# A change to a kernel

A Trainium2 kernel in raw Bass. Each change is traced through the code before it is run; then its result is given, and at the end why.

## The inputs

From the reference program:

~~~python
D_MODEL = 1024
BATCH = 1
SEQ = 512
DEPTH = 1
GRID_W = 64
CTX_LEN = 256
N_FOURIER_GROUPS = 4
FOURIER_GROUP_DIM = 128
FOURIER_WIDTH = N_FOURIER_GROUPS * FOURIER_GROUP_DIM
DN_HEADS = 8
DN_HEAD_DIM = 128
DN_WIDTH = DN_HEADS * DN_HEAD_DIM
DN_CONV = 3
DN_CHUNK = 64
N_DIR = 2
N_BRANCH = 2
D_FF = 2816
FFN_CONV = 3
NORM_EPS = 1e-6
L2_EPS = 1e-6
OFF_F = 0
OFF_Q = OFF_F + FOURIER_WIDTH
OFF_K = OFF_Q + DN_WIDTH
OFF_V = OFF_K + DN_WIDTH
OFF_Z = OFF_V + DN_WIDTH
OFF_B = OFF_Z + DN_WIDTH
OFF_A = OFF_B + N_DIR * DN_HEADS
OFF_G = OFF_A + N_DIR * DN_HEADS
IN_WIDTH = OFF_G + N_BRANCH * D_MODEL
DEPTH_2 = 2
HEAD_DIM = 64
N_HEADS = D_MODEL // HEAD_DIM
INNER = N_HEADS * HEAD_DIM
ROT_DIM = HEAD_DIM // 4
ROPE_THETA = 500000.0
DSWA_GROUPS = ((128, 1), (512, 4), (2048, 16))
N_GROUPS = len(DSWA_GROUPS)
BLOCK = 128
N_MIXERS = 2
EPS = 1e-6
FOX_IN = 4 * INNER + N_HEADS
DSW_IN = 3 * N_GROUPS * INNER + INNER
_drawn_inputs = setup_inputs
def setup_inputs(seed=0):
    out = dict(first_inputs(seed))
    for name, value in second_inputs(seed + 1).items():
        if name != "x":
            out[name + "_2"] = value
    return out
def setup_inputs(seed=0):
    import zlib
    import numpy as np
    out = dict(_drawn_inputs(seed))
    spreads = {}
    factors = {'ctx': 4.86,
     'c_ctx': 8.0,
     'b_ada': 3.541,
     'norm_pre_mix': 6.587,
     'norm_post_mix': 8.0,
     'norm_pre_ffn': 7.285,
     'norm_post_ffn': 8.0,
     'dn_norm': 8.0,
     'norm_g_2': 8.0,
     'fox_q_norm_2': 8.0,
     'fox_k_norm_2': 8.0,
     'dsw_q_norm_2': 8.0,
     'dsw_k_norm_2': 8.0}
    for name, (base, spread) in spreads.items():
        noise = np.random.default_rng([zlib.crc32(name.encode()), seed]).standard_normal(out[name].shape)
        drawn = base * np.exp(spread * noise) if base else spread * noise
        out[name] = __import__('jax').numpy.asarray(drawn.astype(out[name].dtype))
    for name, factor in factors.items():
        out[name] = (out[name] * factor).astype(out[name].dtype)
    return out
~~~

## The kernel

This version passes the check below. Parts that the changes do not touch are left out, as marked.

~~~python
import math
from contextlib import ExitStack, contextmanager
import concourse.bass as bass
import numpy as np
from concourse import mybir
F32 = mybir.dt.float32
F32R = mybir.dt.float32r
I32 = mybir.dt.int32
ALU = mybir.AluOpType
ACT = mybir.ActivationFunctionType
AX = mybir.AxisListType.X
P = 128
SEQ, CTX, DM = 512, 256, 1024
TX, TC, TT = SEQ // P, CTX // P, (SEQ + CTX) // P
KT = DM // P
# ... lines 16 to 20 left out
NA, DA = 16, 64
NG = 3
# ... lines 23 to 31 left out
def constants():
# ... lines 33 to 61 left out
    hs = np.zeros((NA, NA // 2, P))
# ... lines 63 to 70 left out
def build(nc, d, out, dbg=None, upto=99, inject=None):
    es = ExitStack()
    nsem = [0]
    def sem(name):
        return es.enter_context(nc.semaphore(name))
    def sb(stack, name, shape, dt=F32):
        t = stack.enter_context(nc.sbuf_tensor(name, shape, dt))
        place[t.name] = nc.sbuf_base - 4 * int(np.prod(shape[1:]))
        return t
# ... lines 80 to 89 left out
    def rounded(t):
        if t.name not in aliases:
            aliases[t.name] = nc.alloc_sbuf_tensor_at(t.name + "_r", list(t.shape), F32R, offset=place[t.name])
        return aliases[t.name]
    class Link:
        def __init__(self, eng, s, start=0, turn=None, per=0):
            self.eng, self.s, self.n, self.turn, self.per, self.start = eng, s, start, turn, per, start
        def __call__(self, ins):
            ins.then_inc(self.s, 1)
            self.n += 1
            v = self.n if self.turn is None else self.turn * self.per + self.n
            self.eng.wait_ge(self.s, v)
        def end(self):
            assert self.turn is None or self.n - self.start == self.per, (self.n, self.start, self.per)
    class Ring:
        def __init__(self, buf):
            self.bufs, self.bufrs = [buf[:, j] for j in range(2)], [rounded(buf)[:, j] for j in range(2)]
            self.left = False
            self.ready = [sem(f"slab_ready{j}") for j in range(3)]
            self.used = [sem(f"slab_used{j}") for j in range(3)]
# ... lines 110 to 112 left out
        def load(self, sp, slot, src, turn=0):
            o = self.view(slot, src.shape)
            sp.wait_ge(self.used[slot], turn + (self.n[slot] + 1))
# ... lines 116 to 124 left out
        def wait(self, pe, slot, turn=0):
            pe.wait_ge(self.ready[slot], turn * 16 + 16 * (self.n[slot] + 1))
        def passed(self, a, b):
            self.n = [self.n[0] + a, self.n[1] + b]
        def start_split(self, plan, slots, loads0, loads1):
# ... lines 130 to 132 left out
            self.rounded = [sem(f"slab_rounded{j}") for j in range(3)]
            self.split_done = [sem(f"slab_split{j}") for j in range(3)]
        def where(self, q):
            return self.at[self.base + q]
        def uses(self, q):
            j, n = self.where(q)
            return self.used[j], self.n[j] + n + 2
        def load_split(self, sp, q):
            if self.base + q < len(self.plan):
                j, n = self.where(q)
                src = self.plan[self.base + q]
                if self.n[j] + n + 1 > 0:
                    sp.wait_ge(self.used[j], self.n[j] + n + 1)
                dst, half = self.view(j, src.shape), src.shape[1] // 2
                for e in range(2):
                    part = (slice(None), e) if len(src.shape) == 4 else (slice(None), slice(e * half, (e + 1) * half))
                    sp.dma_start(dst[part], src[part]).then_inc(self.ready[j], 16)
# ... lines 150 to 158 left out
        def split(self, dve, q, turn=0, per=0, size=2048, own=None):
# ... lines 160 to 162 left out
            t = turn * (per // 2) if per else 0
            raw, low, hi = self.bufs[j][:, 0:size], self.bufrs[j][:, 0:size], self.bufrs[j][:, 2048:2048 + size]
            dve.wait_ge(self.ready[j], t * 32 + (16 * self.ready0[j] + 32 * (n + 1)))
            nc.vector.tensor_copy(hi, raw).then_inc(self.rounded[j], 1)
            dve.wait_ge(self.rounded[j], t + (n + 1))
            c = own or size
            nc.vector.tensor_tensor(low[:, 0:c], raw[:, 0:c], hi[:, 0:c].bitcast(F32), ALU.subtract).then_inc(self.split_done[j], 1)
        def finish_split(self, dve):
            if self.left:
                self.split(dve, 1)
            self.left = False
        def passed_split(self, n, left=False):
            self.base += n
            self.left = left
        def wait_split(self, pe, q, turn=0, per=0):
            j, n = self.where(q)
            pe.wait_ge(self.split_done[j], (turn * (per // 2) if per else 0) + (n + 1))
    def product3(o, w, a, start, stop):
# ... lines 181 to 187 stand in the diff
            j, _ = ring.where(q + half)
            for m in range(4):
                if half == 0 and before is not None:
                    before(m)
                for k in range(nk // 2):
                    kk = half * (nk // 2) + k
# ... lines 194 to 202 stand in the diff
        return (lambda slab, m, k, kk: [x[:, k, m * P:(m + 1) * P] for x in slab]), (lambda slab, m, k, kk: [x[:, kk, 0:SEQ] for x in act])
    def tm(act, tokens=None):
        tokens = tokens or (lambda x, kk, t: x[:, kk, t * P:(t + 1) * P])
        return (lambda slab, m, k, kk: [tokens(x, kk, m) for x in act]), (lambda slab, m, k, kk: [x[:, k, :] for x in slab])
    with es:
        bank = [es.enter_context(nc.psum_tensor(f"bank{i}", [P, 512], F32)) for i in range(8)]
        sq = sb(es, "squares", [P, 6, P])
        ident, m_le, m_gt, m_ge, m_lt, m_ones = (sq[:, i, :] for i in range(6))
        col = sb(es, "columns", [P, 97])
# ... lines 212 to 215 left out
        gtrow = sb(es, "gate_rows", [P, 2, DM])
        att = sb(es, "attention_masks", [P, 3, P])
        half = sb(es, "minus_half", [P, P])
        small = sb(es, "small_constants", [P, 4, 16])
        xt = sb(es, "x_tm", [P, TX, DM])
        ring = Ring(sb(es, "slab_ring", [P, 2, 4096]))
        s_mm, s_ev, s_st = sem("product_done"), sem("evacuated"), sem("staged")
# ... lines 223 to 225 left out
        def k_halves(w, c, nk=KT):
            w = w.rearrange("(k p) n -> p k n", p=P)
            return [w[:, h * nk // 2:(h + 1) * nk // 2, c:c + 512] for h in range(2)]
        def both(w, c, nk=KT):
            return k_halves(w, c, nk) + k_halves(w, c + 512, nk)
# ... lines 231 to 239 left out
        plan_dsw = both(d["dsw_w_in_2"][0], 3 * NG * DM) + both(d["dsw_w_out_2"][0], 0)
        def split_all(dve, s, hi, x, lo, base=0):
            nc.vector.tensor_copy(hi, x).then_inc(s, 1)
            dve.wait_ge(s, base + 1)
            nc.vector.tensor_tensor(lo, x, hi.bitcast(F32), ALU.subtract).then_inc(s, 1)
# ... lines 245 to 247 left out
        s_ld, s_lc = sem("x_loaded"), sem("ctx_loaded")
# ... lines 249 to 254 left out
        def head_piece(sp, j, h, done):
            src = win[:, :, bass.ds(h * P + PIECE_AT[j], P)]
            sp.dma_start(ring.view(0, [P, 4, KT, P])[:, j], src).then_inc(done, 16)
        def front():
            with ExitStack() as ph:
# ... lines 260 to 268 left out
                s_ra, s_row, s_tr, s_col, s_cs, s_ss, s_rs, s_xn, s_tp, s_rw, s_re, s_rt, s_mod, s_out = map(sem, (
                    "front_rows_a front_rows front_columns_turned front_columns_stored front_c_ready front_sums front_rstd "
                    "front_normed front_turned front_rows_product front_rows_stored front_rows_turned front_mod_chain front_scaled").split())
                s_ev = [sem("front_stored_act"), sem("front_stored_dve")]
                s_w = [sem(f"front_ada_slab{j}") for j in range(4)]
                s_set, s_fold = sem("front_memsets"), sem("front_fold_rows")
# ... lines 275 to 283 left out
                with nc.Block() as block:
                    @block.sync
                    def _(sp):
# ... lines 287 to 293 left out
                        sp.dma_start(xt[:], d["x"][0].rearrange("(t p) n -> p t n", p=P)).then_inc(s_ld, 16)
# ... lines 295 to 298 left out
                        for j in range(2):
                            sp.sem_inc(ring.used[j], 1)
# ... lines 301 to 361 left out
                    def _(pe):
# ... lines 363 to 369 left out
                        def turn(n):
# ... lines 371 to 455 left out
                    def _(pool):
                        pool.wait_ge(s_ss, z["ss"] + nb)
                        nc.gpsimd.tensor_scalar(ss[:, 1, :], ss[:, 0, :], 1.0 / DM, EPS, ALU.mult, ALU.add).then_inc(s_rs, 1)
                        pool.wait_ge(s_rs, z["rs"] + 1)
                        nc.gpsimd.tensor_tensor(ss[:, 2, :], ss[:, 1, :], half[:, 0:nb], ALU.pow).then_inc(s_rs, 1)
# ... lines 461 to 500 left out
        def post_norm(part, ph, name, xin=None, junk=None):
# ... lines 502 to 530 left out
        def first_mixer():
# ... lines 532 to 542 left out
            with ExitStack() as ph:
# ... lines 544 to 557 left out
                D = sb(ph, "decay_units", [P, 12, P])
                DT = sb(ph, "decay_units_t", [P, 8, P])
# ... lines 560 to 567 left out
                S = sb(ph, "state", [P, 2, 2, P])
# ... lines 569 to 610 left out
                WB, AB, CB, HB, XB = (5, 0, 4), (4, 5, 0), (6, 3, 7), (6, 4), (5, 0)
# ... lines 612 to 617 left out
                with nc.Block() as block:
# ... lines 619 to 648 left out
                    def _(pe):
# ... lines 650 to 673 left out
                        def turn(h, more):
# ... lines 675 to 865 left out
                    def _(act):
                        def fill(h, ahead, piece):
                            n = ("q", "ctx", "k", "v").index(piece)
                            ev["projected"].wait(act, h, n + 1, ahead)
                            for j, cols, bk, o in PIECES[piece]:
                                dst = SEQ + 3 if piece == "ctx" else 1
# ... lines 872 to 882 left out
                        def turn(h, more):
# ... lines 884 to 889 left out
                            for n, b in enumerate((5, 6, 4, 0, 5)):
# ... lines 891 to 893 left out
                                dst = D[:, 4 * n:4 * n + 4, :] if n < 3 else DT[:, 4 * n - 12:4 * n - 8, :]
# ... lines 895 to 1032 left out
                    def _(dve):
# ... lines 1034 to 1051 left out
                        def turn(h, more):
# ... lines 1053 to 1112 left out
                            for s, cd in enumerate(STEPS):
# ... lines 1114 to 1130 left out
                                if s >= 2:
# ... lines 1132 to 1135 left out
                                    for dr, c in enumerate(cd):
                                        src = ob[:, dr * P:(dr + 1) * P]
                                        dst = oacc[:, c, :]
# ... lines 1139 to 1204 left out
            with ExitStack() as ph:
# ... lines 1206 to 1213 left out
                hh = sb(ph, "h_high", [P, KT, SEQ])
# ... lines 1215 to 1222 left out
                with nc.Block() as block:
# ... lines 1224 to 1235 left out
                    def _(pe):
# ... lines 1237 to 1255 left out
                        with pe.Fori(0, 2) as i:
                            for n, (src, nk) in enumerate((((hhr, hTr), KT), ((hhr, hTr), KT), ((fTr, for_), 4), ((ohr, oTr), KT))):
                                def before(m):
# ... lines 1259 to 1269 left out
                                slab_products(pe, ring, 2 + 2 * n, bank[4 * (n % 2):4 * (n % 2) + 4], *fm(src), m_pr, i * 16 + (4 * n + 4),
                                              nk=nk, turn=i, per=8, before=before)
# ... lines 1272 to 1295 left out
                    def _(pool):
                        post_pool(pool)
# ... lines 1298 to 1346 left out
                def _(sp):
                    s_inj = sem("inject")
                    sp.wait_ge(s_ld, 16)
                    sp.dma_start(xt[:], d["inject"].rearrange("(t p) n -> p t n", p=P)).then_inc(s_inj, 16)
                    sp.wait_ge(s_inj, 16)
                    plan = (plan_ffn if upto == 6 else []) + (plan_fox if upto in (6, 7) else []) + plan_dsw
                    nf = len(plan_ffn) if upto == 6 else 0
                    ring.start_split(plan, [q % 3 for q in range(nf)] + [q % 2 for q in range(len(plan) - nf)], ring.n[0], ring.n[1])
                    for q in range(2):
                        ring.load_split(sp, q)
                @block.vector
                def _(dve):
                    for q in range(2):
                        ring.split(dve, q)
        def ffn():
            with ExitStack() as fs:
# ... lines 1363 to 1365 left out
                OWN, NS = 1024, FT // 2
# ... lines 1367 to 1377 left out
                with nc.Block() as block:
                    @block.sync
                    def _(sp):
                        for q in range(2, FT + NS):
                            ring.load_split(sp, q)
# ... lines 1383 to 1423 left out
                    def _(pool):
                        def rest(e):
                            j, n = ring.where(e)
                            raw, low, hi = ring.bufs[j][:, OWN:2048], ring.bufrs[j][:, OWN:2048], ring.bufrs[j][:, 2048 + OWN:4096]
# ... lines 1428 to 1469 left out
                    def _(dve):
                        def gate(f):
                            dve.wait_ge(f_s, f + 1)
                            dve.wait_ge(*ring.uses(f))
                            nc.vector.tensor_tensor(gT[:, f, :], gT[:, f, :], bank[4 + f % 4][:], ALU.mult).then_inc(f_g, 1)
# ... lines 1475 to 1498 left out
        def out_project(name, oT_, hi, ahead=True):
# ... lines 1500 to 1502 left out
                def _(sp):
                    for q in range(2, 6 if ahead else 4):
                        ring.load_split(sp, q)
                @block.tensor
                def _(pe):
                    for j in range(2):
                        slab_products(pe, ring, 2 * j, bank[j:8:2], *tm((rounded(hi), rounded(oT_))), o_p, 4 * j + 4)
# ... lines 1510 to 1525 left out
        def fox_heads(slabs, slabsr, load_pair, w_sems, h, gs, oh, gcol, ncT):
            w_ld, w_hi, w_lo = w_sems
            N, NC = KT, TX + 1
            JOBS = ((0, 1), (2,), (3,))
            blocks = [(sum(u + 1 for u in range(us[0])), sum(u + 1 for u in range(us[-1] + 1))) for us in JOBS]
            nunits = [2 * len(us) for us in JOBS]
            before = lambda n, j: 8 * n + sum(nunits[:j])
            crep = gtrow[:].rearrange("p b (a n) -> p b a n", a=2)
            with ExitStack() as ph:
                sem = ph.enter_context(local_sems())
# ... lines 1536 to 1547 left out
                with nc.Block() as block:
                    @block.sync
                    def _(sp):
                        for n in range(2, N):
                            sp.wait_ge(f_p, NC * (n - 1))
                            load_pair(sp, n)
                        sp.wait_ge(f_p, NC * (N - 1))
                        for q in range(2):
                            ring.load_split(sp, q)
# ... lines 1557 to 1657 left out
                    def _(act):
                        def high(n, half):
                            j = 2 * (n % 2) + half
                            act.wait_ge(w_ld[j], 64 * (n // 2 + 1))
                            nc.scalar.copy(slabsr[:, j, 2048:4096], slabs[:, j, 0:2048]).then_inc(w_hi[j], 1)
# ... lines 1663 to 1746 left out
                    def _(pool):
                        for n in range(N):
                            pool.wait_ge(f_sm, n + 1)
                            nc.gpsimd.tensor_tensor(ss[:, 1, :], ss[:, 0, :], small[:, 3, :], ALU.add).then_inc(f_rs, 1)
                            pool.wait_ge(f_rs, 2 * n + 1)
                            nc.gpsimd.tensor_tensor(ss[:, 2, :], ss[:, 1, :], half[:, 0:16], ALU.pow).then_inc(f_rs, 1)
                    @block.vector
                    def _(dve):
                        def low(n, half):
                            j = 2 * (n % 2) + half
                            dve.wait_ge(w_hi[j], n // 2 + 1)
                            nc.vector.tensor_tensor(slabsr[:, j, 0:2048], slabs[:, j, 0:2048], slabsr[:, j, 2048:4096].bitcast(F32),
                                                    ALU.subtract).then_inc(w_lo[j], 1)
# ... lines 1760 to 1782 left out
                        def store_out(n):
# ... lines 1784 to 1789 left out
                            nc.vector.tensor_tensor(rounded(gs)[:, n, :], gs[:, n, :], rounded(oh)[:, n, :].bitcast(F32), ALU.subtract).then_inc(f_sp, 1)
# ... lines 1791 to 1793 left out
                        def norm(n):
                            dve.wait_ge(f_rs, 2 * n + 2)
                            xu = qk[:, n % 2].rearrange("p t (u n) -> p (t u) n", n=DA)
                            nc.vector.tensor_tensor(xu, xu, ss[:, 2, :].unsqueeze(2).broadcast_to([P, 16, DA]), ALU.mult).then_inc(f_n, 1)
# ... lines 1798 to 1822 left out
        def fox():
            fw = d["fox_w_in_2"][0].rearrange("(k p) n -> p k n", p=P)
            with ExitStack() as fs:
                sem = fs.enter_context(local_sems())
                room = sb(fs, "fox_slab_room", [P, 2, 4096])
# ... lines 1828 to 1830 left out
                gs = sb(fs, "fox_gate_fm", [P, KT, SEQ])
# ... lines 1832 to 1834 left out
                hh = sb(fs, "fox_h_high", [P, KT, SEQ])
                gcol = sb(fs, "fox_gains", [P, 2])
                w_qkvg = fw[:, :, 0:4 * DM].rearrange("p k (i n) -> p k i n", i=4)
                w_ld, w_hi, w_lo = ([sem(f"fox_slab_{x}{j}") for j in range(4)] for x in ("loaded", "high", "low"))
                def load_pair(sp, n):
                    for half in range(2):
                        j = 2 * (n % 2) + half
                        dst = slabs[:, j, 0:2048].rearrange("p (k i n) -> p k i n", k=4, i=4)
                        for x in range(4):
                            sp.dma_start(dst[:, :, x], w_qkvg[:, 4 * half:4 * half + 4, x, n * P:(n + 1) * P]).then_inc(w_ld[j], 16)
                with ExitStack() as ph:
# ... lines 1846 to 1848 left out
                    with nc.Block() as block:
                        @block.sync
                        def _(sp):
                            sp.dma_start(wf[:], fw[:, :, 4 * DM:4 * DM + NA]).then_inc(s_hc, 16)
                            sp.dma_start(bf[:], d["fox_b_f_2"].broadcast_to([P, NA])).then_inc(s_hc, 16)
                            for a in range(2):
                                for i, g in enumerate(("fox_q_norm_2", "fox_k_norm_2")):
                                    sp.dma_start(gcol[DA * a:DA * a + DA, i:i + 1], d[g].rearrange("a n -> n a")).then_inc(s_hc, 16)
                            for n in range(2):
                                load_pair(sp, n)
                            sp.wait_ge(s_hc, 16 * 6)
                    o, n = ROWS_A["g2"]
                    norm_stage("fox", [(xt, 0, col[:, o:o + KT], None)], h)
                    g_mm, g_d, g_a, g_s = sem("forget_products"), sem("forget_dve_chain"), sem("forget_act"), sem("fox_h_split")
                    with nc.Block() as block:
                        @block.tensor
                        def _(pe):
                            for b in range(TX):
                                for k in range(KT):
                                    last = nc.tensor.matmul(bank[0][:, NA * b:NA * b + NA], h[:, k, b * P:(b + 1) * P], wf[:, k, :], start=(k == 0), stop=(k == KT - 1))
                            last.then_inc(g_mm, 1)
                            pe.wait_ge(g_d, 10)
                            for b in range(TX):
                                for s in range(b + 1):
                                    last = nc.tensor.matmul(bank[1][0:NA, b * P:(b + 1) * P], t[:, 5, s, :], m_le if s == b else m_ones, start=(s == 0), stop=(s == b))
                            last.then_inc(g_mm, 1)
                        @block.vector
                        def _(dve):
                            link = Link(dve, g_d)
                            dve.wait_ge(g_mm, 1)
                            f = bank[0][:, 0:TX * NA].rearrange("p (b n) -> p b n", n=NA)
                            link(nc.vector.tensor_scalar(gcol[:, 1:2], gcol[:, 1:2], float(DA) ** 0.5, None, ALU.mult))
                            link(nc.vector.tensor_tensor(t[:, 0], f, bf[:].unsqueeze(1).broadcast_to([P, TX, NA]), ALU.add))
# ... lines 1882 to 1886 left out
                            link(nc.vector.tensor_tensor(t[:, 1], t[:, 3], t[:, 1], ALU.subtract))
                            link(nc.vector.tensor_tensor(t[:, 1], t[:, 4], t[:, 1], ALU.add))
                            link(nc.vector.tensor_scalar(t[:, 0], t[:, 0], 0.0, None, ALU.min))
                            link(nc.vector.tensor_tensor(t[:, 5], t[:, 0], t[:, 1], ALU.subtract))
                            split_all(dve, g_s, rounded(hh)[:], h[:], rounded(h)[:])
                        @block.scalar
                        def _(act):
                            act.wait_ge(g_d, 4)
                            nc.scalar.activation(t[:, 3], t[:, 2], ACT.Exp).then_inc(g_a, 1)
                            act.wait_ge(g_a, 1)
                            nc.scalar.activation(t[:, 4], t[:, 3], ACT.Ln, bias=1.0).then_inc(g_a, 1)
                            act.wait_ge(g_mm, 2)
                            nc.scalar.mul(ncT[:], bank[1][0:NA, :], -1.0).then_inc(g_a, 1)
                fox_heads(slabs, slabsr, load_pair, (w_ld, w_hi, w_lo), (rounded(hh), rounded(h)), gs, oh, gcol, ncT)
                out_project("fox", gs, oh, ahead=False)
        if upto != 8:
            fox()
# ... lines 1904 to 1930 stand in the diff
            UNITS = lambda g: BAND if g == 0 else BLOCKS
            JOBS = lambda g: ((0, 1), (2, 3)) if g == 0 else ((0, 1, 2, 3),)
            nj = [len(JOBS(g)) for g, i in PAIRS]
            job0 = [sum(nj[:n]) for n in range(N + 1)]
            before = lambda n, j: 2 * sum(len(js) for js in JOBS(PAIRS[n][0])[:j]) + 8 * n
            first = lambda g, u: sum(x[4] for x in UNITS(g)[:u])
            with ExitStack() as ph:
                sem = ph.enter_context(local_sems())
                qk = sb(ph, "dsw_qk_tm", [P, 2, TX, 256])
                v = sb(ph, "dsw_v_tm", [P, 3, TX, P])
                sqb = gtrow[:, 0].rearrange("p (t n) -> p t n", t=TX)
# ... lines 1942 to 1947 left out
                f_order = [sem("dsw_high_reordered"), sem("dsw_low_reordered")]
# ... lines 1949 to 1955 left out
                f_p, f_raw, f_sq, f_sm, f_rs, f_ch, f_n, f_t, f_st, f_s, f_mx, f_ex, f_pt, f_ps, f_o, f_os = (sem("dsw_" + x) for x in (
                    "chunk_projected chunk_stored squared sums rstd norm_chain normed turned fm_stored scores_ready max_ready probs_ready "
                    "probs_turned probs_stored out_products out_stored").split())
                def tokens(x, k, n, t):
                    return x[:, k + 1 if n < FIRST else k, t * P:(t + 1) * P]
                with nc.Block() as block:
                    @block.sync
                    def _(sp):
                        for n in range(2, N):
                            sp.wait_ge(f_p, 4 * (n - 1))
                            load_pair(sp, n)
                        for q in range(2):
                            sp.wait_ge(f_p, 4 * (N - 1 + ring.where(q)[0]))
                            ring.load_split(sp, q)
                    @block.tensor
                    def _(pe):
# ... lines 1972 to 1986 left out
                        def scores(n, j):
                            g = PAIRS[n][0]
                            pe.wait_ge(f_st, 2 * n + 2)
                            if before(n, j):
                                pe.wait_ge(f_mx, before(n, j))
                            us = JOBS(g)[j]
                            for u in us:
                                q, _b, _c, k0, nk = UNITS(g)[u]
# ... lines 1995 to 2000 left out
                        def turn_probs(n, j):
                            g = PAIRS[n][0]
                            pe.wait_ge(f_ex, before(n, j) + 2 * len(JOBS(g)[j]))
# ... lines 2004 to 2011 left out
                        def outputs(n, j):
# ... lines 2013 to 2016 left out
                            for u in JOBS(g)[j]:
                                q, _b, _c, k0, nk = UNITS(g)[u]
# ... lines 2019 to 2061 left out
                    def _(act):
                        def high(n, half):
                            j = 2 * (n % 2) + half
                            act.wait_ge(w_ld[j], 48 * (n // 2 + 1))
                            nc.scalar.copy(slabsr[:, j, 1536:3072], slabs[:, j, 0:1536]).then_inc(w_hi[j], 1)
# ... lines 2067 to 2080 left out
                        def exps(n, j):
                            g, i = PAIRS[n]
                            m = before(n, j)
                            for u in JOBS(g)[j]:
                                q, _b, _c, k0, nk = UNITS(g)[u]
# ... lines 2086 to 2138 left out
                    def _(pool):
                        for n in range(N):
                            pool.wait_ge(f_sm, n + 1)
                            nc.gpsimd.tensor_tensor(ss[:, 1, :], ss[:, 0, :], small[:, 3, :], ALU.add).then_inc(f_rs, 1)
                            pool.wait_ge(f_rs, 2 * n + 1)
                            nc.gpsimd.tensor_tensor(ss[:, 2, :], ss[:, 1, :], half[:, 0:16], ALU.pow).then_inc(f_rs, 1)
                    @block.vector
                    def _(dve):
                        link = Link(dve, f_ch)
                        def low(n, half):
                            j = 2 * (n % 2) + half
                            dve.wait_ge(w_hi[j], n // 2 + 1)
                            nc.vector.tensor_tensor(slabsr[:, j, 0:1536], slabs[:, j, 0:1536], slabsr[:, j, 1536:3072].bitcast(F32),
                                                    ALU.subtract).then_inc(w_lo[j], 1)
                        def maxima(n, j):
# ... lines 2154 to 2158 left out
                            for u in us:
                                q, _b, _c, k0, nk = UNITS(g)[u]
# ... lines 2161 to 2219 left out
        def dsw():
# ... lines 2221 to 2225 left out
            with ExitStack() as fs:
                sem = fs.enter_context(local_sems())
                room = sb(fs, "dsw_slab_room", [P, 4096])
# ... lines 2229 to 2231 left out
                O = sb(fs, "dsw_out_fm", [P, NG, KT, SEQ])
                h = sb(fs, "dsw_h_fm", [P, KT + 1, SEQ])
                hh = sb(fs, "dsw_h_high", [P, KT + 1, SEQ])
                stats = sb(fs, "dsw_stats", [P, NG, 2, NA, TX])
                gains = sb(fs, "dsw_gains", [P, NG, 2, 2, DA])
                cs = sb(fs, "rope_cos_sin", [P, 2, 2 * TX, 8])
                PAIRS = [(g, i) for g in range(NG) for i in range(KT)]
                w_qkv = d["dsw_w_in_2"][0][:, 0:3 * NG * DM].rearrange("(k p) (i g n) -> p k i g n", p=P, i=3, g=NG)
                w_ld, w_hi, w_lo = ([sem(f"dsw_slab_{x}{j}") for j in range(4)] for x in ("loaded", "high", "low"))
                def load_pair(sp, n):
                    g, i = PAIRS[n]
                    for half in range(2):
                        j = 2 * (n % 2) + half
                        dst = slabs[:, j, 0:1536].rearrange("p (k i n) -> p k i n", k=4, i=3)
                        for x in range(3):
                            sp.dma_start(dst[:, :, x], w_qkv[:, 4 * half:4 * half + 4, x, g, i * P:(i + 1) * P]).then_inc(w_ld[j], 16)
                with ExitStack() as ph:
# ... lines 2249 to 2251 left out
                    r_l, r_d, r_a = sem("rope_loads"), sem("rope_setup_chain"), sem("rope_tables")
                    with nc.Block() as block:
                        @block.sync
                        def _(sp):
# ... lines 2256 to 2259 left out
                            for i, g in enumerate(("dsw_q_norm_2", "dsw_k_norm_2")):
                                for a in range(2):
                                    sp.dma_start(gains[:, :, i, a, :], d[g].broadcast_to([P, NG, DA])).then_inc(r_l, 16)
# ... lines 2263 to 2265 left out
                        def _(dve):
                            link = Link(dve, r_d)
# ... lines 2268 to 2270 left out
                            link(nc.vector.tensor_tensor(t[:, 1], t[:, 0, :, 0:1].broadcast_to([P, 2 * TX, 8]), inv[:].unsqueeze(1).broadcast_to([P, 2 * TX, 8]), ALU.mult))
# ... lines 2272 to 2279 left out
                            link(nc.vector.tensor_scalar(t[:, 4], t[:, 4], TOP, -TOP, ALU.min, ALU.max))
                        @block.scalar
                        def _(act):
                            act.wait_ge(r_d, 13)
                            nc.scalar.activation(cs[:, 0], t[:, 4], ACT.Sin).then_inc(r_a, 1)
                            nc.scalar.activation(cs[:, 1], t[:, 3], ACT.Sin).then_inc(r_a, 1)
                o, n = ROWS_A["g2"]
                norm_stage("dsw", [(xt, 0, col[:, o + KT:o + 2 * KT], None)], h, hi=hh, at=1)
                dsw_heads(slabs, slabsr, load_pair, PAIRS, (w_ld, w_hi, w_lo), (rounded(hh), rounded(h)), O, stats, gains, cs)
# ... lines 2289 to 2382 stand in the diff
        "positions_2", "norm_g_2", "fox_w_in_2", "fox_b_f_2", "fox_q_norm_2", "fox_k_norm_2", "fox_w_out_2",
        "dsw_w_in_2", "dsw_q_norm_2", "dsw_k_norm_2", "dsw_w_out_2"]
def kernel(**inputs):
    import concourse.bacc as bacc
    from concourse.bass_utils import run_bass_kernel_spmd
    nc = bacc.Bacc("TRN2", target_bir_lowering=False, num_devices=1)
    arrays, d = {}, {}
    for name, a in [(n, inputs[n]) for n in _INS] + list(constants().items()):
# ... lines 2391 to 2398 left out
~~~

## The check

Each version is built for the chip and then run in the instruction-level simulator with its race detector on. The run must end, and the outputs must be finite and agree with the reference within bounds. A version can fail by a data race, a semaphore race, a deadlock, NaN or inf, wrong values, a read of memory that it has not written, or a refusal by the build. The simulator fills memory that was never written with NaN and refuses most reads of bytes that still belong to an earlier tile.

## Change 1, to the kernel above

~~~diff
--- before.py
+++ after.py
@@ -181,7 +181,7 @@
         for n, (i, j) in enumerate(((0, 0), (0, 1), (1, 0))):
             last = nc.tensor.matmul(o, w[i], a[j], start=start and n == 0, stop=stop and n == 2)
         return last
-    def slab_products(pe, ring, q, outs, w_of, a_of, done, value, nk=8, turn=0, per=0, before=None):
+    def slab_products(pe, ring, q, outs, w_of, a_of, done, value, nk=8, turn=0, per=0, before=None, after=None):
         for half in range(2):
             ring.wait_split(pe, q + half, turn, per)
             slab = ring.halves(q + half, [P, nk // 2, 512])
@@ -194,9 +194,11 @@
                     last = product3(outs[m][:], w_of(slab, m, k, kk), a_of(slab, m, k, kk), half == 0 and k == 0, half == 1 and k == nk // 2 - 1)
                 if half == 1:
                     last.then_inc(done, 1)
-            if half == 0:
-                last.then_inc(ring.used[j], 1)
-            else:
+                elif m == 3:
+                    last.then_inc(ring.used[j], 1)
+                if after is not None:
+                    after(half, m)
+            if half == 1:
                 pe.wait_ge(done, value)
                 pe.sem_inc(ring.used[j], 1)
     def fm(act):
@@ -1904,27 +1906,6 @@
         if upto == 7:
             dbg("x3", xt[:])
             return
-        def gate_project(name, h, dst):
-            p, s = sem(name + "_gate_products"), sem(name + "_gate_stored")
-            with nc.Block() as block:
-                @block.sync
-                def _(sp):
-                    for q in range(2, 6):
-                        ring.load_split(sp, q)
-                @block.tensor
-                def _(pe):
-                    for j in range(2):
-                        slab_products(pe, ring, 2 * j, bank[4 * j:4 * j + 4], *fm(h), p, 4 * j + 4)
-                @block.vector
-                def _(dve):
-                    for q in range(2, 5):
-                        ring.split(dve, q)
-                @block.scalar
-                def _(act):
-                    for m in range(8):
-                        act.wait_ge(p, m + 1)
-                        nc.scalar.activation(dst[:, m, :].rearrange("p (n s) -> p s n", s=4), bank[m][:].rearrange("p (s n) -> p s n", s=4), ACT.Silu).then_inc(s, 1)
-            ring.passed_split(4, left=True)
         def dsw_heads(slabs, slabsr, load_pair, PAIRS, w_sems, h, O, stats, gains, cs):
             w_ld, w_hi, w_lo = w_sems
             N = len(PAIRS)
@@ -2289,94 +2270,174 @@
                 ph = fs.enter_context(ExitStack())
                 gs = sb(ph, "dsw_gate_fm", [P, KT, SEQ])
                 wrk = sb(ph, "dsw_weighted", [P, 2 * NG, SEQ])
-                gate_project("dsw", (rounded(hh), rounded(h)), gs)
-                with ExitStack() as ph:
-                    lse = sb(ph, "dsw_lse", [P, 2, NG, TX, NA])
-                    lns = sb(ph, "dsw_ln_sums", [P, NG, NA, TX])
-                    lt = gtrow[0:NA].rearrange("p a n -> p (a n)").rearrange("p (g n) -> p g n", g=NG + 1)
-                    rden = sb(ph, "dsw_weight_sum_inverse", [NA, SEQ])[:]
-                    hs = sb(ph, "head_to_rows", [NA, NA // 2, P])
-                    w = wrk[:].rearrange("p (b g) n -> p b g n", b=2)
-                    c_s, c_l, c_a, c_d, c_t, c_e, c_r, c_m, c_o = map(sem, (
-                        "combine_split combine_loads combine_ln combine_dve combine_turned combine_act combine_rep combine_scaled combine_out").split())
-                    with nc.Block() as block:
-                        @block.sync
-                        def _(sp):
-                            sp.dma_start(hs[:], d["k_hs"]).then_inc(c_l, 16)
-                        @block.scalar
-                        def _(act):
-                            nc.scalar.activation(lns[:], stats[:, :, 1], ACT.Ln).then_inc(c_a, 1)
+                lse = sb(ph, "dsw_lse", [P, 2, NG, TX, NA])
+                lns = sb(ph, "dsw_ln_sums", [P, NG, NA, TX])
+                lt = gtrow[0:NA].rearrange("p a n -> p (a n)").rearrange("p (g n) -> p g n", g=NG + 1)
+                rden = sb(ph, "dsw_weight_sum_inverse", [NA, SEQ])[:]
+                hs = sb(ph, "head_to_rows", [NA, NA // 2, P])
+                hsr = rounded(hs)
+                ltr = rounded(room)[0:NA, 0:2 * NG * SEQ].rearrange("p (a g n) -> p a g n", a=2, g=NG)
+                w = wrk[:].rearrange("p (b g) n -> p b g n", b=2)
+                oc, ocl, och = O[:, 0], rounded(O)[:, 0], rounded(O)[:, 1]
+                e_g, e_s, e_hi, e_p, e_a, e_st = map(sem, (
+                    "end_gate_products end_gate_stored end_slab_high end_out_products end_residual_added out_stored").split())
+                c_l, c_h, c_a, c_d, c_t, c_r, c_m, c_o, c_hi, c_lo = map(sem, (
+                    "combine_loads combine_heads_rounded combine_act combine_dve combine_turned combine_rep combine_scaled combine_out "
+                    "combine_high combine_low").split())
+                GB = [[bank[b] for b in (1, 3, 5, 7)], [bank[b] for b in (0, 2, 4, 6)]]
+                TB = [[bank[b] for b in (0, 2, 4)], [bank[b] for b in (6, 0, 2)]]
+                CB = [bank[b] for b in (1, 3, 5)]
+                out_rows = out[0].rearrange("(t p) n -> p t n", p=P)
+                with nc.Block() as block:
+                    @block.sync
+                    def _(sp):
+                        sp.dma_start(hs[:], d["k_hs"]).then_inc(c_l, 16)
+                        for q in range(2, 8):
+                            ring.load_split(sp, q)
+                        for j in range(2):
+                            c = slice(512 * j, 512 * j + 512)
+                            for t in range(TX):
+                                sp.wait_ge(e_a, 4 * j + t + 1)
+                                sp.dma_start(out_rows[:, t, c], xt[:, t, c]).then_inc(e_st, 16)
+                        sp.wait_ge(e_st, 16 * 8)
+                    @block.tensor
+                    def _(pe):
+                        def turn_lse(x):
                             for g in range(NG):
-                                act.wait_ge(c_t, g + 1)
-                                if g == 0:
-                                    nc.scalar.copy(lt[:, g, :], bank[g][0:NA, :]).then_inc(c_a, 1)
-                                else:
-                                    nc.scalar.copy(lt[:, g, :].rearrange("p (n s) -> p s n", s=4), bank[g][0:NA, :].rearrange("p (s n) -> p s n", s=4)).then_inc(c_a, 1)
-                            act.wait_ge(c_d, 7)
-                            nc.scalar.activation(lt[:, 0:NG, :], lt[:, 0:NG, :], ACT.Exp).then_inc(c_a, 1)
-                        @block.tensor
-                        def _(pe):
-                            pe.wait_ge(c_d, 2)
-                            for x in range(2):
-                                for g in range(NG):
-                                    for b in range(TX):
-                                        last = nc.tensor.transpose(bank[NG * x + g][0:NA, b * P:(b + 1) * P], lse[:, x, g, b, :], ident)
-                                    last.then_inc(c_t, 1)
-                            pe.wait_ge(c_l, 16)
-                            pe.wait_ge(c_d, 14)
-                            for m in range(KT):
-                                for g in range(NG):
-                                    if m >= 2:
-                                        pe.wait_ge(c_m, NG * (m - 2) + g + 1)
-                                    nc.tensor.matmul(bank[3 * (m % 2) + g][:], hs[:, m, :], lt[:, g, :], start=True, stop=True).then_inc(c_r, 1)
-                        @block.vector
-                        def _(dve):
-                            link = Link(dve, c_d)
-                            dve.wait_ge(c_a, 1)
-                            link(nc.vector.tensor_tensor(lse[:, 0].rearrange("p g t h -> p g h t"), lns[:], stats[:, :, 0], ALU.subtract))
-                            link(nc.vector.reciprocal(lse[:, 1].rearrange("p g t h -> p g h t"), stats[:, :, 1]))
-                            dve.wait_ge(c_a, 4)
-                            link(nc.vector.tensor_tensor(lt[:, 3, :], lt[:, 0, :], lt[:, 1, :], ALU.max))
-                            link(nc.vector.tensor_tensor(lt[:, 3, :], lt[:, 3, :], lt[:, 2, :], ALU.max))
+                                if x and g:
+                                    pe.wait_ge(c_a, g + 1)
+                                for b in range(TX):
+                                    last = nc.tensor.transpose(TB[x][g][0:NA, b * P:(b + 1) * P], lse[:, x, g, b, :], ident)
+                                last.then_inc(c_t, 1)
+                        def rep_weights(m):
                             for g in range(NG):
-                                link(nc.vector.tensor_tensor(lt[:, g, :], lt[:, g, :], lt[:, 3, :], ALU.subtract))
-                            dve.wait_ge(c_a, 5)
-                            link(nc.vector.tensor_tensor(lt[:, 3, :], lt[:, 0, :], lt[:, 1, :], ALU.add))
-                            link(nc.vector.tensor_tensor(lt[:, 3, :], lt[:, 3, :], lt[:, 2, :], ALU.add))
-                            link(nc.vector.reciprocal(rden, lt[:, 3, :]))
-                            dve.wait_ge(c_t, 2 * NG)
+                                if m:
+                                    pe.wait_ge(c_m, NG * (m - 1) + g + 1)
+                                elif g == 0:
+                                    pe.wait_ge(c_h, 1)
+                                    pe.wait_ge(c_d, 16)
+                                    pe.wait_ge(e_s, 4)
+                                for a in range(2):
+                                    last = nc.tensor.matmul(CB[g][:], hsr[:, m, :], ltr[:, a, g, :], start=(a == 0), stop=(a == 1))
+                                last.then_inc(c_r, 1)
+                        def after_gate(half, m):
+                            if (half, m) == (1, 0):
+                                pe.wait_ge(c_d, 2)
+                                turn_lse(0)
+                            if (half, m) == (1, 2):
+                                turn_lse(1)
+                        def before_gate(m):
+                            if m == 0:
+                                pe.wait_ge(c_d, 13)
+                        def weights_in_gate(half, m):
+                            if (half, m) in ((0, 3), (1, 1), (1, 3)):
+                                rep_weights(((0, 3), (1, 1), (1, 3)).index((half, m)))
+                        def before_out(m):
+                            if m == 0:
+                                pe.wait_ge(e_s, 8)
+                                pe.wait_ge(c_lo, 4)
+                        def weights_in_out(half, m):
+                            if half == 0 and m % 2:
+                                rep_weights(4 + m // 2)
+                            if (half, m) == (0, 3):
+                                rep_weights(6)
+                                rep_weights(7)
+                                pe.wait_ge(c_lo, 8)
+                        slab_products(pe, ring, 0, GB[0], *fm((rounded(hh), rounded(h))), e_g, 4, after=after_gate)
+                        slab_products(pe, ring, 2, GB[1], *fm((rounded(hh), rounded(h))), e_g, 8, before=before_gate, after=weights_in_gate)
+                        rep_weights(3)
+                        slab_products(pe, ring, 4, GB[1], *tm((och, ocl)), e_p, 4, before=before_out, after=weights_in_out)
+                        slab_products(pe, ring, 6, GB[0], *tm((och, ocl)), e_p, 8, before=lambda m: pe.wait_ge(c_m, NG * KT) if m == 0 else None)
+                    @block.scalar
+                    def _(act):
+                        def gate(m):
+                            act.wait_ge(e_g, m + 1)
+                            nc.scalar.activation(gs[:, m, :].rearrange("p (n s) -> p s n", s=4), GB[m // 4][m % 4][:].rearrange("p (s n) -> p s n", s=4),
+                                                 ACT.Silu).then_inc(e_s, 1)
+                        def high(m):
+                            act.wait_ge(c_o, 3 * m + 3)
+                            nc.scalar.copy(och[:, m, :], oc[:, m, :]).then_inc(c_hi, 1)
+                        nc.scalar.activation(lns[:], stats[:, :, 1], ACT.Ln).then_inc(c_a, 1)
+                        for g in range(NG):
+                            act.wait_ge(c_t, g + 1)
+                            if g == 0:
+                                nc.scalar.copy(lt[:, g, :], TB[0][g][0:NA, :]).then_inc(c_a, 1)
+                            else:
+                                nc.scalar.copy(lt[:, g, :].rearrange("p (n s) -> p s n", s=4), TB[0][g][0:NA, :].rearrange("p (s n) -> p s n", s=4)).then_inc(c_a, 1)
+                        act.wait_ge(c_d, 7)
+                        nc.scalar.activation(lt[:, 0:NG, :], lt[:, 0:NG, :], ACT.Exp).then_inc(c_a, 1)
+                        for m in range(4):
+                            gate(m)
+                        high(0)
+                        for m in range(4, 8):
+                            gate(m)
+                        for m in range(1, KT):
+                            high(m)
+                    @block.vector
+                    def _(dve):
+                        link = Link(dve, c_d)
+                        dve.wait_ge(c_a, 1)
+                        link(nc.vector.tensor_tensor(lse[:, 0].rearrange("p g t h -> p g h t"), lns[:], stats[:, :, 0], ALU.subtract))
+                        link(nc.vector.reciprocal(lse[:, 1].rearrange("p g t h -> p g h t"), stats[:, :, 1]))
+                        dve.wait_ge(c_l, 16)
+                        nc.vector.tensor_copy(hsr[:], hs[:]).then_inc(c_h, 1)
+                        dve.wait_ge(c_a, 4)
+                        link(nc.vector.tensor_tensor(lt[:, 3, :], lt[:, 0, :], lt[:, 1, :], ALU.max))
+                        link(nc.vector.tensor_tensor(lt[:, 3, :], lt[:, 3, :], lt[:, 2, :], ALU.max))
+                        for g in range(NG):
+                            link(nc.vector.tensor_tensor(lt[:, g, :], lt[:, g, :], lt[:, 3, :], ALU.subtract))
+                        ring.split(dve, 2)
+                        dve.wait_ge(c_a, 5)
+                        link(nc.vector.tensor_tensor(lt[:, 3, :], lt[:, 0, :], lt[:, 1, :], ALU.add))
+                        link(nc.vector.tensor_tensor(lt[:, 3, :], lt[:, 3, :], lt[:, 2, :], ALU.add))
+                        link(nc.vector.reciprocal(rden, lt[:, 3, :]))
+                        dve.wait_ge(c_t, 2 * NG)
+                        for g in range(NG):
+                            r, e = TB[1][g][0:NA, :], lt[:, g, :]
+                            if g:
+                                r, e = r.rearrange("p (s n) -> p s n", s=4), e.rearrange("p (n s) -> p s n", s=4)
+                            link(nc.vector.tensor_tensor(e, e, r, ALU.mult))
+                        link(nc.vector.tensor_tensor(lt[:, 0:NG, :], lt[:, 0:NG, :], rden.unsqueeze(1).broadcast_to([NA, NG, SEQ]), ALU.mult))
+                        link(nc.vector.tensor_copy(ltr[:, 0], lt[:, 0:NG, :]))
+                        link(nc.vector.tensor_tensor(ltr[:, 1], lt[:, 0:NG, :], ltr[:, 0].bitcast(F32), ALU.subtract))
+                        ring.split(dve, 3)
+                        def low(m):
+                            dve.wait_ge(c_hi, m + 1)
+                            nc.vector.tensor_tensor(ocl[:, m, :], oc[:, m, :], och[:, m, :].bitcast(F32), ALU.subtract).then_inc(c_lo, 1)
+                        for m in range(KT):
+                            if m >= 2:
+                                dve.wait_ge(c_o, 3 * (m - 1))
+                                low(m - 2)
                             for g in range(NG):
-                                r, e = bank[NG + g][0:NA, :], lt[:, g, :]
-                                if g:
-                                    r, e = r.rearrange("p (s n) -> p s n", s=4), e.rearrange("p (n s) -> p s n", s=4)
-                                link(nc.vector.tensor_tensor(e, e, r, ALU.mult))
-                            link(nc.vector.tensor_tensor(lt[:, 0:NG, :], lt[:, 0:NG, :], rden.unsqueeze(1).broadcast_to([NA, NG, SEQ]), ALU.mult))
-                            for m in range(KT + 2):
-                                if m >= 2:
-                                    dve.wait_ge(c_o, 3 * (m - 1))
-                                    split_all(dve, c_s, rounded(hh)[:, m - 2, :], h[:, m - 2, :], rounded(h)[:, m - 2, :], 2 * (m - 2))
-                                for g in range(NG if m < KT else 0):
-                                    dve.wait_ge(c_r, NG * m + g + 1)
-                                    nc.vector.tensor_tensor(w[:, m % 2, g], O[:, g, m, :], bank[3 * (m % 2) + g][:], ALU.mult).then_inc(c_m, 1)
-                            ring.finish_split(dve)
-                        @block.gpsimd
-                        def _(pool):
-                            for m in range(KT):
-                                pool.wait_ge(c_m, NG * (m + 1))
-                                v = w[:, m % 2]
-                                nc.gpsimd.tensor_tensor(v[:, 0], v[:, 0], v[:, 1], ALU.add).then_inc(c_o, 1)
-                                pool.wait_ge(c_o, 3 * m + 1)
-                                nc.gpsimd.tensor_tensor(v[:, 0], v[:, 0], v[:, 2], ALU.add).then_inc(c_o, 1)
-                                pool.wait_ge(c_o, 3 * m + 2)
-                                nc.gpsimd.tensor_tensor(h[:, m, :], v[:, 0], gs[:, m, :], ALU.mult).then_inc(c_o, 1)
-                out_project("dsw", h, hh)
+                                dve.wait_ge(c_r, NG * m + g + 1)
+                                nc.vector.tensor_tensor(w[:, m % 2, g], O[:, g, m, :], CB[g][:], ALU.mult).then_inc(c_m, 1)
+                            if m == 2:
+                                ring.split(dve, 4)
+                            if m == 6:
+                                ring.split(dve, 5)
+                        for m in range(KT - 2, KT):
+                            low(m)
+                        ring.split(dve, 6)
+                        for j in range(2):
+                            if j == 1:
+                                ring.split(dve, 7)
+                            for t in range(TX):
+                                dve.wait_ge(e_p, 4 * j + t + 1)
+                                c = slice(512 * j, 512 * j + 512)
+                                nc.vector.tensor_tensor(xt[:, t, c], xt[:, t, c], GB[1 - j][t][:], ALU.add).then_inc(e_a, 1)
+                    @block.gpsimd
+                    def _(pool):
+                        for m in range(KT):
+                            pool.wait_ge(c_m, NG * (m + 1))
+                            v = w[:, m % 2]
+                            nc.gpsimd.tensor_tensor(v[:, 0], v[:, 0], v[:, 1], ALU.add).then_inc(c_o, 1)
+                            pool.wait_ge(c_o, 3 * m + 1)
+                            nc.gpsimd.tensor_tensor(v[:, 0], v[:, 0], v[:, 2], ALU.add).then_inc(c_o, 1)
+                            pool.wait_ge(c_o, 3 * m + 2)
+                            if m % 4 == 0:
+                                pool.wait_ge(e_s, m + 4)
+                            nc.gpsimd.tensor_tensor(oc[:, m, :], v[:, 0], gs[:, m, :], ALU.mult).then_inc(c_o, 1)
         dsw()
-        s_out = sem("out_stored")
-        with nc.Block() as block:
-            @block.sync
-            def _(sp):
-                sp.dma_start(out[0].rearrange("(t p) n -> p t n", p=P), xt[:]).then_inc(s_out, 16)
-                sp.wait_ge(s_out, 16)
 _OUTS = [((1, SEQ, DM), "float32")]
 _INS = ["x", "c", "ctx", "c_ctx", "w_ada", "b_ada", "norm_pre_mix", "norm_post_mix", "norm_pre_ffn", "norm_post_ffn",
         "w_in", "conv_qkv", "a_log", "dt_bias", "dn_norm", "w_fourier", "w_dn", "w_out", "w_up", "conv_ffn", "w_down",
~~~

### Trace

1. The diff, hunk by hunk.
   - `slab_products` gains `after`. The half-0 `used` increment moves to the `m == 3` product, and the half-1 path keeps `pe.wait_ge(done, value)` and `sem_inc`.
   - `gate_project` is removed: its loads 2 to 5, splits 2 to 4, Silu stores and `passed_split`.
   - The end of `dsw` becomes one block: gate projection, combine, output projection, residual and store. It uses banks `GB`, `TB`, `CB`, semaphores `e_*` and `c_*`, the aliases `hsr`, `ltr`, `och`, `ocl`, and ring slabs 0 to 7.
   - The final store block goes; stores now run per 128x512 piece, waited at `16 * 8`.

2. The helper. In half 0, m = 3 gives `last.then_inc(ring.used[j], 1)` on the last matmul of the slab. The Trainium skill states that matmuls complete in program order, so that increment covers all of the slab's reads, as before. `after(half, m)` runs after the increment is attached. Callers without `after` see the same stream. This closes.

3. New operands and bytes. `ltr` takes 2 * 3 * 512 = 3072 of the 4096 columns of `room`, on 16 partitions. It is written by links 15 and 16 before `pe.wait_ge(c_d, 16)`. `hsr` is written by DVE after `c_l` 16, and PE waits `c_h` 1. `och` is `rounded(O)[:, 1]` and `ocl` is `rounded(O)[:, 0]`, aliases over O's own bytes. GpSimd touches only `w`, `gs` and `oc`, all SBUF. The declared `lse`, `lns`, `rden` and `hs` sat beside `gs` and `wrk` before too, so space does not grow there.

4. Does `high(m)` destroy `O[:, 1, m]` before DVE has read it? ACT waits `c_o` 3m+3, which the pool raises only after `c_m` 3(m+1), that is after all three DVE multiplies for m. The pool's write of `oc[:, m]` follows the same wait. This closes by the chain `c_m` then `c_o`.

5. PSUM banks.
   - The first gate product uses 1, 3, 5, 7. `turn_lse(0)` uses 0, 2, 4 and `turn_lse(1)` uses 6, 0, 2.
   - For x = 1, g = 1, PE waits `c_a` 2: the Ln plus the copy out of bank 0. For g = 2 it waits `c_a` 3: the copy out of bank 2.
   - The second gate product opens banks 0, 2, 4, 6 after `c_d` 13. DVE's three multiplies out of `TB[1]` are links 11 to 13, and bank 4's copy is within the `c_a` 4 that DVE had already awaited.
   - `CB` is 1, 3, 5; `rep_weights(0)` waits `e_s` 4, so gates 0 to 3 have left those banks. No conflict appears.

6. Early progress by counts.
   - DVE links: 1, 2 (lse); 3, 4 (max); 5, 6, 7 (subtract); `split(2)`; 8, 9, 10; 11, 12, 13; 14; 15; 16; `split(3)`.
   - PE at (1, 0) waits `c_d` 2, which needs only ACT's Ln. ACT copies raise `c_a` to 4, DVE reaches 7, and the Exp gives `c_a` 5.
   - `split(2)` needs load 2, which needs slab 0's `used`, raised at half 0 m = 3. Load 3 needs the half-1 `sem_inc` after `e_g` 4, which PE reaches by itself. PE then starts slab 2 and gets `c_d` 13.
   - The chain runs with no cycle so far.

7. The weight loop, first trips. `weights_in_gate` issues `rep_weights(0)` at (0, 3), `rep_weights(1)` at (1, 1) and `rep_weights(2)` at (1, 3). Each waits `c_m` of the previous m.
   - DVE m = 0 needs `c_r` 1 to 3 and m = 1 needs 4 to 6.
   - At m = 2 it waits `c_o` 3. The pool needs `e_s` 4 for m = 0, and ACT has stored gates 0 to 3. Then `low(0)` waits `c_hi` 1, from ACT's `high(0)`, and `c_lo` becomes 1.
   - DVE then takes `c_r` 7 to 9 and does `split(4)`, whose load needs slab 2's `used`, already raised.

8. Middle trips. After `e_g` 8, PE issues `rep_weights(3)`, which needs `c_m` 7 to 9, all from m = 2. `c_r` reaches 12. DVE m = 3 waits `c_o` 6 and runs `low(1)`; ACT does `high(1)` after gates 4 to 7, which `e_g` 8 releases. `c_lo` is 2. DVE takes `c_r` 10 to 12.

9. Next question: which weights does PE issue before it asks for `c_lo`? The next PE call is `slab_products(pe, ring, 4, GB[1], ..., before=before_out, after=weights_in_out)`. The helper calls `before(m)` at half 0 before the matmuls of m. With m = 0 it runs `pe.wait_ge(e_s, 8)` and `pe.wait_ge(c_lo, 4)`. The first weight this call issues is `rep_weights(4 + m // 2)` at half 0, m = 1, that is `rep_weights(4)`, behind that wait. At this point `c_r` stands at 3 * 4 = 12.

10. What DVE needs to raise `c_lo` to 4. The loop body is `if m >= 2: dve.wait_ge(c_o, 3 * (m - 1)); low(m - 2)`, then the multiplies.
   - At m = 4: waits `c_o` 9 (pool m = 2, which needs `c_m` 9, met), then `low(2)`, so `c_lo` = 3.
   - Still at m = 4: `dve.wait_ge(c_r, NG * m + g + 1)` with g = 0 is `c_r` 13.
   - `low(3)` comes only at m = 5, after all three multiplies of m = 4.

   So DVE stands at `c_r` >= 13 with `c_lo` = 3, and PE stands at `c_lo` >= 4 with `c_r` = 12.

11. Can another increment release either? `c_lo` is raised only inside `low`, once per call, on DVE. `c_r` is raised only by `rep_weights` on PE. The ten names of the `c_*` map match ten strings, so neither semaphore is aliased by a shifted list. ACT reaches `high(3)`, since `c_o` 12 needs only `c_m` 12 from m = 3, but `c_hi` does not advance DVE past `c_r` 13. The pool stops at m = 4 for `c_m` 15. SP waits for slab space or `e_a`. Both engine streams are in order, so the cycle holds on every schedule.

12. Remaining places. The later waits `c_lo` 8, `c_m` 24, `split(6)`, `split(7)` and the eight stores counted to `16 * 8` are consistent, but none is reached. No PE step before the stall was found with an unordered access, and no wait can be met by two sources.

13. Forecast. The only fault found is the PE-DVE cycle at `before_out`: `c_lo` 4 needs `low(3)`, which follows DVE's m = 4 multiplies, which need `rep_weights(4)`, issued after that same wait. It depends on no timing and is met before any output is stored, so the run should stop there.

Verdict before the run: it deadlocks (chance of passing: 3 in 100).

### Result

The version deadlocked.

~~~text
DeadlockException: Deadlock detected!
simulate(): machine quiescent with 49 timeline(s) still parked — deadlock:
  core 0 I-16504: parked on SemWait { wait: SyncWait { sync_type: semaphore, id: 103, ant_name: Some("slab_used0"), wait_mode: sem_ge_imm, wait_value: Some(32), wait_reg: None }, receive_overhead_ns: 0 }
  core 0 I-16795: parked on SemWait { wait: SyncWait { sync_type: semaphore, id: 218, ant_name: Some("combine_low"), wait_mode: sem_ge_imm, wait_value: Some(4), wait_reg: None }, receive_overhead_ns: 29 }
~~~

## Trying a fix

Steps 9 to 11 found it: the PE wait on "combine_low" for 4 is `pe.wait_ge(c_lo, 4)` in `before_out`. A repair must issue `rep_weights(4)` ahead of that wait and keep each later m issued once; moving `low(3)` would not help without m = 3's chain.

~~~diff
--- before.py
+++ after.py
@@ -2339,7 +2339,6 @@
                         def weights_in_out(half, m):
                             if half == 0 and m % 2:
-                                rep_weights(4 + m // 2)
+                                rep_weights(5 + m // 2)
                             if (half, m) == (0, 3):
-                                rep_weights(6)
                                 rep_weights(7)
                                 pe.wait_ge(c_lo, 8)
@@ -2347,4 +2346,5 @@
                         slab_products(pe, ring, 2, GB[1], *fm((rounded(hh), rounded(h))), e_g, 8, before=before_gate, after=weights_in_gate)
                         rep_weights(3)
+                        rep_weights(4)
                         slab_products(pe, ring, 4, GB[1], *tm((och, ocl)), e_p, 4, before=before_out, after=weights_in_out)
                         slab_products(pe, ring, 6, GB[0], *tm((och, ocl)), e_p, 8, before=lambda m: pe.wait_ge(c_m, NG * KT) if m == 0 else None)
~~~

`rep_weights(4)` needs only `c_m` 10 to 12 and raises `c_r` to 15, so DVE finishes m = 4 and reaches `low(3)`. Weights 5, 6 and 7 follow in the product and cover `split(5)` and `c_lo` 8. Banks 1, 3 and 5 stay apart from `GB[1]`. The remaining risk is a fault in the output products, the later in-place halves of `O` or the stores, which the first run never reached. Chance of passing: 87 in 100.

The patched version passed the check.

The run confirms that the patch cures the cycle; on a chip it was not run. All three edits ran together. The price is part of the interleaving: weights 4 now precede the output product. No other printed place needs mending. The try says that a repair "must issue `rep_weights(4)` ahead of that wait", which is too strict. The chain of m = 3 that it asks for before `low(3)` can move is already there: at the stall `c_m` is 12, so `c_o` 12 and `c_hi` 4 follow, and `low(3)` placed before the multiplies of m = 4 would release PE as well (not run).

## Why change 1 failed

The rule, from the code: a wait must not precede, on its own queue, the increment that its producer needs first. Before the change `out_project` had its own block after the combine, so the tensor engine had issued every weight before any output product.

A chip would hang as well (not run): the Trainium skill's page on hangs names unsatisfiable semaphore waits as a cause.

The trace in hindsight. The forecast was right. Steps 9 and 10 decided it, and their counts hold. Two earlier details are false and change nothing. Step 6 says `e_g` 4 is something "which PE reaches by itself"; on the way `turn_lse(1)` waits `c_a` 2 and 3, from the scalar engine's copies, and those can run because `turn_lse(0)` has raised `c_t`. Step 7 says "Each waits `c_m` of the previous m"; `rep_weights(0)` waits `c_h` 1, `c_d` 16 and `e_s` 4 instead. Step 6 also leans on slabs 0 and 1 being split in left-out lines. Step 11's "slab space or `e_a`" is settled as slab space. Step 12 called the later waits consistent, and the patched version ran through them.

To carry over. When work is interleaved into another product through `before` and `after` callbacks, set the semaphore count each wait needs beside what the producing engine can reach with only the instructions issued ahead of that wait, for every trip up to the wait.
